# A change to a kernel

A Trainium2 kernel in raw Bass. Each change is traced through the code before it is run; then its result is given, and at the end why.

## The inputs

From the reference program:

~~~python
D_MODEL = 2048
BATCH = 1
SEQ = 512
DEPTH = 1
HEAD_DIM = 128
D_MIX = D_MODEL
N_HEADS_A = 8
N_KV_A = 2
N_HEADS_B = 8
N_KV_B = 2
D_FF = 4 * D_MODEL
D_PLE = 256
GRID_W = 64
BLOCK_Q = 128
WINDOW = 128
N_BUCKETS = 32
MAX_DISTANCE = 128
ROPE_THETA = 10000.0
EPS = 1e-6
NEG_INF = -1e30
Q_A = N_HEADS_A * HEAD_DIM
KV_A = N_KV_A * HEAD_DIM
Q_B = N_HEADS_B * HEAD_DIM
KV_B = N_KV_B * HEAD_DIM
D_IN_PROJ = Q_A + 2 * KV_A + Q_B + 2 * KV_B
kernel_name = "hybrid_axial_window_sink_encoder_layer"
_drawn_inputs = setup_inputs
def setup_inputs(seed: int = 0) -> dict:
    key = jax.random.key(seed)
    ks = jax.random.split(key, 20)
    f32 = jnp.float32
    def nrm(k, shape, scale):
        return jax.random.normal(k, shape, f32) * scale
    def gain(k, shape):
        return 1.0 + 0.02 * jax.random.normal(k, shape, f32)
    return {
        "x": nrm(ks[0], (BATCH, SEQ, D_MODEL), 1.0),
        "p": nrm(ks[1], (DEPTH, BATCH, SEQ, D_PLE), 1.0),
        "attn_norm_g": gain(ks[2], (DEPTH, D_MODEL)),
        "w_in": nrm(ks[3], (DEPTH, D_MODEL, D_IN_PROJ), D_MODEL ** -0.5),
        "q_norm_g": gain(ks[4], (DEPTH, HEAD_DIM)),
        "k_norm_g": gain(ks[5], (DEPTH, HEAD_DIM)),
        "sink_logits": nrm(ks[6], (DEPTH, N_HEADS_B), 1.0),
        "w_out": nrm(ks[7], (DEPTH, D_MIX, D_MODEL), D_MIX ** -0.5),
        "mlp_norm_g": gain(ks[8], (DEPTH, D_MODEL)),
        "w_up": nrm(ks[9], (DEPTH, D_MODEL, D_FF), D_MODEL ** -0.5),
        "w_down": nrm(ks[10], (DEPTH, D_FF, D_MODEL), D_FF ** -0.5),
        "ple_w": nrm(ks[11], (DEPTH, D_PLE, D_MODEL), D_PLE ** -0.5),
        "ple_norm_g": gain(ks[12], (DEPTH, D_MODEL)),
        "gate_norm_g": gain(ks[13], (DEPTH, D_MODEL)),
        "w_gate": nrm(ks[14], (DEPTH, D_MODEL, D_MODEL), D_MODEL ** -0.5),
        "rel_bias_table": nrm(ks[15], (N_BUCKETS, N_HEADS_B), 0.5),
        "final_norm_g": gain(ks[16], (D_MODEL,)),
    }
def setup_inputs(seed=0):
    import zlib
    import numpy as np
    out = dict(_drawn_inputs(seed))
    spreads = {}
    factors = {'attn_norm_g': 8.0,
     'q_norm_g': 8.0,
     'k_norm_g': 8.0,
     'sink_logits': 8.0,
     'mlp_norm_g': 9.494,
     'ple_norm_g': 200.0,
     'gate_norm_g': 173.267,
     'final_norm_g': 24.68}
    for name, (base, spread) in spreads.items():
        noise = np.random.default_rng([zlib.crc32(name.encode()), seed]).standard_normal(out[name].shape)
        drawn = base * np.exp(spread * noise) if base else spread * noise
        out[name] = __import__('jax').numpy.asarray(drawn.astype(out[name].dtype))
    for name, factor in factors.items():
        out[name] = (out[name] * factor).astype(out[name].dtype)
    return out
~~~

## The kernel

This version passes the check below. Parts that the changes do not touch are left out, as marked.

~~~python
import concourse.bass as bass
from concourse import mybir
from contextlib import ExitStack
P = 128
SEQ, D, FF, D_PLE, HD = 512, 2048, 8192, 256, 128
TT = SEQ // P
KT = D // P
COLS = 512
CB = D // COLS
HEADS, KVH = 8, 2
GQ = HEADS // KVH
QW, KW = HEADS * HD, KVH * HD
BUCKETS, WINDOW = 32, 128
EPS = 1e-6
SCALE = HD ** -0.5
SLAB = 4
RAW_SLOTS, SPLIT_SLOTS = 8, 4
AHEAD = SPLIT_SLOTS
CHUNK = 2048
CHUNKS = FF // CHUNK
IN_COLS = [0, COLS, QW, 2 * QW + 2 * KW, QW + 2 * KW, QW + 2 * KW + COLS]
U_IN = 0
U_OUT = U_IN + 6 * KT
U_MLP = U_OUT + CB * KT
U_GATE = U_MLP + CHUNKS * 2 * CB * KT
U_PLE = U_GATE + KT
U_GATE1 = U_PLE + CB * (D_PLE // P)
G_OUT = 6
G_MLP = G_OUT + CB
G_PLE = G_MLP + CHUNKS * 2 * CB
HEAD_GROUPS = [(0, 4), (4, HEADS), (HEADS, HEADS + KVH)]
N_ATTN, N_MLP, N_GATE, N_PLE, N_FINAL = range(5)
def fill():
    gaps = [("start", n) for n in range(4)] + [(t, n) for t in range(2 * HEADS) for n in range(4)]
    plan, at = {}, 0
    for first, units, n in ((U_IN + 4 * KT, 6, 4), (U_IN + 4 * KT + 6, 10, 16), (U_IN + 5 * KT, 16, 24), (U_OUT, 14, 24)):
        quarters = [(first + q // 4, (first + q // 4) % KT, q % 4) for q in range(4 * units)]
        for i in range(n):
            plan[gaps[at + i]] = quarters[len(quarters) * i // n:len(quarters) * (i + 1) // n]
        at += n
    return plan
FILL = fill()
FILLED_OUT = 14
RAW_HEADS = 10
Q_OF_B_ENDS = [next(g for g in FILL if U_IN + n * KT + KT - 1 in [u for u, _, j in FILL[g] if j == 3]) for n in (4, 5)]
MOVES = {(5, 1): 0, (5, 3): 1, (6, 1): 2, (6, 3): 3, (7, 1): 4, (7, 3): 5, (8, 1): 6, (8, 3): 7, (9, 3): 8, (10, 3): 9}
def units_of(gap):
    return [u for u, _, j in FILL[gap] if j == 3]
REL0, PITCH = 2 * P - 1, 512
def build(nc, x, p, attn_norm_g, w_in, q_norm_g, k_norm_g, sink_logits, w_out, mlp_norm_g, w_up, w_down,
          ple_w, ple_norm_g, gate_norm_g, w_gate, rel_bias_table, final_norm_g,
          c_ident, c_cos, c_sin, c_onehot, c_mask, out):
    f32, f32r, bf16 = mybir.dt.float32, mybir.dt.float32r, mybir.dt.bfloat16
    ALU, ACT, AX = mybir.AluOpType, mybir.ActivationFunctionType, mybir.AxisListType
    ds = bass.ds
    w_in_v = w_in[0].rearrange("(k p) n -> p k n", p=P)
    w_out_v = w_out[0].rearrange("(k p) n -> p k n", p=P)
    w_up_v = w_up[0].rearrange("(k p) n -> p k n", p=P)
    w_down_v = w_down[0].rearrange("(k p) n -> p k n", p=P)
    w_gate_v = w_gate[0].rearrange("(k p) n -> p k n", p=P)
    ple_v = ple_w[0].rearrange("(k p) n -> p k n", p=P)
    x_v = x[0].rearrange("(t p) d -> p t d", p=P)
    out_v = out[0].rearrange("(t p) d -> p t d", p=P)
    p_v = p[0, 0].rearrange("(t p) d -> p t d", p=P)
    bias_scratch = nc.dram_tensor("bias_scratch", (HEADS, P * PITCH), f32, kind="Internal").ap()
    ctx = ExitStack()
    with ctx:
        def sem(name):
            return ctx.enter_context(nc.semaphore(name))
        base = -(-nc.sbuf_base // 32) * 32
        arena = nc.sbuf_usable_end - base
        ctx.enter_context(nc.sbuf_tensor("arena", [P, arena // 32 * 32 - 32], mybir.dt.uint8))
        place = [base]
        def sb(name, shape, dt, at=None):
            size = 2 if dt == bf16 else 4
            for n in shape[1:]:
                size *= n
            if at is None:
                at = place[0]
                place[0] += -(-size // 32) * 32
            assert at + size <= nc.sbuf_usable_end, (name, at + size)
            return nc.alloc_sbuf_tensor_at(name, shape, dt, offset=at)
        raw = sb("raw", [P, RAW_SLOTS, COLS], f32)
        w_hi = sb("w_hi", [P, SPLIT_SLOTS, COLS], f32r)
        w_lo = sb("w_lo", [P, SPLIT_SLOTS, COLS], f32r)
        A = place[0]
        act_hi = sb("act_hi", [P, KT, SEQ], f32r)
        act_lo = sb("act_lo", [P, KT, SEQ], f32r)
        H = place[0]
        h = sb("h", [P, TT, D], f32)
        R = place[0]
# ... lines 92 to 138 left out
        o += 2 * PITCH * 4
        assert o <= R + 2 * KT * SEQ * 4
        mid_hi = sb("mid_hi", [P, KT, SEQ], f32r, at=R)
        mid_lo = sb("mid_lo", [P, KT, SEQ], f32r, at=R + KT * SEQ * 4)
        def raw_out(t):
            return qk_tok[:, :, t * HD:(t + 1) * HD]
        def wide_tile(a):
            return a.rearrange("p (t n) -> p t n", t=TT)
        e = sb("e", [P, TT, D], f32, at=A)
        ple_gain = sb("ple_gain", [P, D], f32, at=A + TT * D * 4)
        final_gain = sb("final_gain", [P, D], f32, at=A + (TT + 1) * D * 4)
        p_hi = sb("p_hi", [P, D_PLE // P, SEQ], f32r, at=A + (TT + 2) * D * 4)
        p_lo = sb("p_lo", [P, D_PLE // P, SEQ], f32r, at=A + (TT + 2) * D * 4 + 2 * SEQ * 4)
        p_tok = sb("p_tok", [P, TT, D_PLE], f32, at=A + (TT + 2) * D * 4 + 4 * SEQ * 4)
        bank = ctx.enter_context(nc.psum_tensor("bank", [P, 8, COLS], f32))
        slab_in = [sem("slab_in0"), sem("slab_in1")]
        split_hi, split_lo = sem("split_hi"), sem("split_lo")
        unit_used = sem("unit_used")
        bank_read = sem("bank_read")
        x_in = [sem(f"x_in{j}") for j in range(CB)]
        x_again = [sem(f"x_again{j}") for j in range(TT)]
        consts_in = {n: sem(f"{n}_in") for n in ("ident", "cos", "sin", "attn_g", "mlp_g", "gate_g", "q_g", "k_g", "sink",
                                                   "onehot", "table", "mask")}
        ready = sem("ready")
        tr_done = sem("tr_done")
        tr_hi, tr_lo = sem("tr_hi"), sem("tr_lo")
        sumsq_done = sem("sumsq_done")
        pool_step = sem("pool_step")
        rstd_ready = sem("rstd_ready")
        diag_ready = sem("diag_ready")
        row_mm, row_ready = sem("row_mm"), sem("row_ready")
        bias_mm, bias_sum, bias_out = sem("bias_mm"), sem("bias_sum"), sem("bias_out")
        bias_in = [sem("bias_in0"), sem("bias_in1")]
        v_hi_done, temp_full, k_hi_done, kb_ready = sem("v_hi_done"), sem("temp_full"), sem("k_hi_done"), sem("kb_ready")
        sq_ready, head_sum, head_norm = sem("sq_ready"), sem("head_sum"), sem("head_norm")
        gained, rope_step = sem("gained"), sem("rope_step")
# ... lines 175 to 192 left out
        block = ctx.enter_context(nc.Block())
        def band(n):
            return max(n - 1, 0), min(n + 2, TT)
        @block.sync
        def _(sp):
            def slab(s, parity, src, known):
                if not known or s >= 2:
                    sp.wait_ge(split_lo, SLAB * (s - 1))
                sp.dma_start(raw[:, parity * SLAB:(parity + 1) * SLAB, :], src).then_inc(slab_in[parity], 16)
            def group(s, src, col, known=False, row=0):
                for q in range(KT // SLAB):
                    slab(s + q, q % 2, src[:, ds(row + q * SLAB, SLAB), ds(col, COLS)], known)
            sp.dma_start(ident[:, :], c_ident).then_inc(consts_in["ident"], 16)
            sp.dma_start(norm_g[:, 0, :], attn_norm_g).then_inc(consts_in["attn_g"], 16)
            for b in range(CB):
                sp.dma_start(h[:, :, b * COLS:(b + 1) * COLS], x_v[:, :, b * COLS:(b + 1) * COLS]).then_inc(x_in[b], 16)
                if b < 2:
                    slab(b, b, w_in_v[:, b * SLAB:(b + 1) * SLAB, 0:COLS], True)
            for s in range(2, CB):
                slab(s, s % 2, w_in_v[:, s * SLAB:(s + 1) * SLAB, 0:COLS], True)
            for g, col in enumerate(IN_COLS):
                if g:
                    group(g * CB, w_in_v, col, known=True)
            with sp.Fori(0, CB) as g:
                group(U_OUT // SLAB + g * CB, w_out_v, g * COLS)
            with sp.Fori(0, CHUNKS) as c:
                with sp.Fori(0, CB) as g:
                    group(U_MLP // SLAB + c * (2 * CB * CB) + g * CB, w_up_v, c * CHUNK + g * COLS)
                with sp.Fori(0, CB) as g:
                    group(U_MLP // SLAB + CB * CB + c * (2 * CB * CB) + g * CB, w_down_v, g * COLS, row=c * KT)
            group(U_GATE // SLAB, w_gate_v, 0)
            for s in range(2):
                sp.wait_ge(split_lo, SLAB * (U_PLE // SLAB + s - 1))
                for b in range(2):
                    half = raw[:, s * SLAB + 2 * b:s * SLAB + 2 * b + 2, :]
                    col = (2 * s + b) * COLS
                    sp.dma_start(half, ple_v[:, :, col:col + COLS]).then_inc(slab_in[s], 16)
            with sp.Fori(1, CB) as g:
                group(U_GATE1 // SLAB - CB + g * CB, w_gate_v, g * COLS)
            for j in range(TT):
                sp.wait_ge(normed_out[j], 2)
                sp.dma_start(out_v[:, j, :], h[:, j, :]).then_inc(stored, 16)
            sp.wait_ge(stored, 16 * TT)
        @block.gpsimd
        def _(pool):
# ... lines 238 to 253 left out
            def step(instruction):
                instruction.then_inc(pool_step, 1)
                steps[0] += 1
                pool.wait_ge(pool_step, steps[0])
            def to_rstd(dst, src, n, power):
                step(pool.tensor_scalar(dst, src, 1.0 / n, EPS, ALU.mult, ALU.add))
                pool.wait_ge(ready, 2)
                return pool.tensor_tensor(dst, dst, power, ALU.pow)
            def norm_stats(which):
                pool.wait_ge(sumsq_done, CB * TT * (which + 1))
                part = [sumsq[:, which, q, :] for q in range(CB)]
                for q in range(1, CB):
                    step(pool.tensor_tensor(part[0], part[0], part[q], ALU.add))
                to_rstd(rstd[:, which, :], part[0], D, half_power[:, 0, :]).then_inc(rstd_ready, 1)
            def diagonals(which):
                pool.wait_ge(rstd_ready, which + 1)
                pool.wait_ge(consts_in["ident"], 16)
                for j in range(TT):
                    pool.tensor_scalar(temp[:, 0, j * P:(j + 1) * P], ident[:, :], rstd[:, which, j:j + 1], 1.0,
                                       ALU.mult, ALU.mult).then_inc(diag_ready, 1)
            norm_stats(N_ATTN)
            diagonals(N_ATTN)
            for g, (c0, c1) in enumerate(HEAD_GROUPS):
                nh, cols = c1 - c0, slice(c0 * HD, c1 * HD)
                if g:
                    pool.wait_ge(head_sum, g)
                for j in range(TT):
                    pool.wait_ge(bank_read, 4 * g + j + 1)
                    pool.tensor_tensor(squares[:, j, 0:nh * HD], qk_tok[:, j, cols], qk_tok[:, j, cols], ALU.mult).then_inc(sq_ready, 1)
                pool.wait_ge(head_sum, g + 1)
                to_rstd(head_rstd[:, :, c0:c1], head_sumsq[:, :, c0:c1], HD, half_power[:, :, 0:nh]).then_inc(head_norm, 1)
# ... lines 285 to 288 left out
                    def wide(t, a):
                        return t[:, j, a * HD // 4:(a + 1) * HD // 4].unsqueeze(1).unsqueeze(1).to_broadcast([P, nh, 2, HD // 4])
# ... lines 291 to 322 left out
            for n in range(TT * (CB - 1)):
                pool.wait_ge(sumsq_done, CB * TT * N_FINAL + n + 1)
                j, cols = n % TT, slice(n // TT * COLS, (n // TT + 1) * COLS)
                pool.tensor_tensor(h[:, j, cols], h[:, j, cols], final_gain[:, cols], ALU.mult).then_inc(h_gained, 1)
            part = sumsq[:, N_FINAL, 0, :]
            for q in range(1, CB - 1):
# ... lines 329 to 335 left out
        def _(pe):
            def three(out_, a, b, start, stop, skip=False):
                (ah, al), (bh, bl) = a, b
                pe.matmul(out_, ah, bh, start=start, stop=False, skip_group_check=skip)
                pe.matmul(out_, ah, bl, start=False, stop=False, skip_group_check=skip)
                return pe.matmul(out_, al, bh, start=False, stop=stop, skip_group_check=skip)
            def weights(slot, a=0, b=COLS):
                return w_hi[:, slot, a:b], w_lo[:, slot, a:b]
            def acts(k, a=0, b=SEQ):
                return act_hi[:, k, a:b], act_lo[:, k, a:b]
            def mids(k, a=0, b=SEQ):
                return mid_hi[:, k, a:b], mid_lo[:, k, a:b]
            def unit(u, k, multiply):
                pe.wait_ge(split_lo, u + (k + 1))
                multiply(k, k % SPLIT_SLOTS).then_inc(unit_used, 1)
            def token_bank(b0, k, slot, j, source):
                return three(bank[:, b0 + j, :], source(k, j * P, (j + 1) * P), weights(slot), k == 0, k == KT - 1)
            def feature_bank(b0, k, slot, j, source):
                return three(bank[:, b0 + j, :], weights(slot, j * P, (j + 1) * P), source(k), k == 0, k == KT - 1)
            def token_major(b0, source, bank_wait=None):
                def multiply(k, slot):
                    for j in range(TT):
                        if bank_wait and k == 0:
                            bank_wait(j)
                        last = token_bank(b0, k, slot, j, source)
                    return last
                return multiply
            def feature_major(b0, source):
                def multiply(k, slot):
                    for j in range(COLS // P):
                        last = feature_bank(b0, k, slot, j, source)
                    return last
                return multiply
            def kv_of_b(b0):
                def multiply(k, slot):
                    for j in range(KVH):
                        feature_bank(b0, k, slot, j, acts)
                    for j in range(TT):
                        last = three(bank[:, b0 + 2 + j // 2, (j % 2) * KW:(j % 2 + 1) * KW], acts(k, j * P, (j + 1) * P),
                                     weights(slot, KW, 2 * KW), k == 0 and j % 2 == 0, k == KT - 1 and j % 2 == 1, skip=True)
                    return last
                return multiply
            def group(u, multiply, hooks=None):
                for k in range(KT):
                    if hooks and k in hooks:
                        hooks[k]()
                    unit(u, k, multiply)
            def transpose_tile(f, b0):
                for j in range(TT):
                    last = pe.transpose(bank[:, b0 + f % 4, j * P:(j + 1) * P], h[:, j, f * P:(f + 1) * P], ident[:, :])
                last.then_inc(tr_done, 1)
            def transpose_x(b):
                pe.wait_ge(x_in[b], 16)
                pe.wait_ge(consts_in["ident"], 16)
                for f in range(4 * b, 4 * b + 4):
                    if f >= 4:
                        pe.wait_ge(tr_lo, f - 3)
                    transpose_tile(f, 4)
            def transpose_h(q, g, b0):
                def hook():
                    pe.wait_ge(bank_read, 4 * (g + 1))
                    for f in range(4 * q, 4 * q + 4):
                        transpose_tile(f, b0)
                return hook
            def rstd_to_row(turn):
                pe.wait_ge(tr_lo, (turn + 1) * KT)
                pe.wait_ge(diag_ready, TT * (turn + 1))
                pe.wait_ge(ready, 1)
                for j in range(TT):
                    last = pe.matmul(bank[:, 4, j * P:(j + 1) * P], ones[:, :], temp[:, 0, j * P:(j + 1) * P], start=True, stop=True)
                last.then_inc(row_mm, 1)
            transpose_x(0)
            transpose_x(1)
            for b in range(CB):
                for k in range(4 * b, 4 * b + 4):
                    if k == KT - 1:
                        rstd_to_row(0)
                    if k == 4 * b:
                        pe.wait_ge(tr_lo, 4 * b + 4)
                    unit(U_IN, k, token_major(0, acts))
                if b + 2 < CB:
                    transpose_x(b + 2)
            pe.wait_ge(row_ready, 1)
            group(U_IN + KT, token_major(4, acts))
            def bias_rows_mm():
                pe.wait_ge(bank_read, 8)
                pe.wait_ge(consts_in["table"], 16)
                pe.wait_ge(consts_in["onehot"], 16)
                pe.matmul(bank[0:HEADS, 4, :], table[:, :], onehot[:, :], start=True, stop=True).then_inc(bias_mm, 1)
            pe.wait_ge(bank_read, 4)
            group(U_IN + 2 * KT, token_major(0, acts), {8: bias_rows_mm})
            pe.wait_ge(bank_read, 8)
            pe.wait_ge(bias_sum, 1)
            group(U_IN + 3 * KT, kv_of_b(4))
            pe.wait_ge(bank_read, 12)
            def fill(gap):
                for u, k, j in FILL[gap]:
                    if j == 0:
                        pe.wait_ge(split_lo, u + 1)
                        if u >= U_OUT:
                            pe.wait_ge(o_lo_done, k + 1)
                    if k == 0 and u > U_IN + 4 * KT:
                        pe.wait_ge(bank_read, 4 * (u // KT - 1) + j + 1)
                    if u >= U_OUT:
                        last = token_bank(0, k, k % SPLIT_SLOTS, j, acts)
                    else:
                        last = feature_bank(0, k, k % SPLIT_SLOTS, j, acts)
                    if j == 3:
                        last.then_inc(unit_used, 1)
            def transpose_qk(c, to):
                for j in range(TT):
                    last = pe.transpose(bank[:, to, j * P:(j + 1) * P], qk_tok[:, j, c * HD:(c + 1) * HD], ident[:, :])
                return last
            def scores(t, n):
                is_b = t >= HEADS
                tiles = TT * t + n
                if n == 0 and t < HEADS or t == 0:
                    pe.wait_ge(qt_ready, t + 1)
                if n == 0 and is_b:
# ... lines 455 to 458 left out
                if 2 <= tiles <= TT * HEADS + 1:
                    pe.wait_ge(exp_done, tiles - 1)
                elif tiles > TT * HEADS + 1:
                    pe.wait_ge(biased, tiles - 1 - TT * HEADS)
                khi, klo = (kb_hi, kb_lo) if is_b else (ka_hi, ka_lo)
                kv = t % HEADS // GQ
                lo, hi = band(n) if is_b else (0, TT)
                three(bank[:, 4 + n % 2, 0:(hi - lo) * P], (qt_hi[:, t % 2, n * P:(n + 1) * P], qt_lo[:, t % 2, n * P:(n + 1) * P]),
                      (khi[:, kv, lo * P:hi * P], klo[:, kv, lo * P:hi * P]), True, True).then_inc(scored, 1)
            def transpose_probs(t, m):
                is_b = t >= HEADS
                if TT * t + m:
                    pe.wait_ge(pt_lo_done, TT * t + m)
                if m == 0 and t + 1 < HEADS:
                    pe.wait_ge(qt_ready, t + 2)
                lo, hi = band(m) if is_b else (0, TT)
                pe.wait_ge(normed, TT * t + hi)
                for n in range(lo, hi):
                    k = m - band(n)[0] if is_b else m
                    last = pe.transpose(bank[:, 6, n * P:(n + 1) * P], probs[:, t % 2, n, k * P:(k + 1) * P], ident[:, :])
                last.then_inc(pt_done, 1)
            def apply_probs(t, m):
                is_b = t >= HEADS
                pe.wait_ge(pt_lo_done, TT * t + m + 1)
                if m == 0:
                    if t > RAW_HEADS:
                        pe.wait_ge(o_lo_done, t)
                    elif t:
                        pe.wait_ge(o_raw_done, t)
                lo, hi = band(m) if is_b else (0, TT)
                col = (KW if is_b else 0) + t % HEADS // GQ * HD
                last = three(bank[:, 7, lo * P:hi * P], (v_hi[:, m, col:col + HD], v_lo[:, m, col:col + HD]),
# ... lines 491 to 534 left out
            group(U_OUT + KT, token_major(4, acts), {8: transpose_h(0, G_OUT, 0)})
            pe.wait_ge(tr_lo, KT + 4)
            group(U_OUT + 2 * KT, token_major(0, acts), {8: transpose_h(1, G_OUT + 1, 4)})
            pe.wait_ge(tr_lo, KT + 8)
            group(U_OUT + 3 * KT, token_major(4, acts), {8: transpose_h(2, G_OUT + 2, 0)})
            pe.wait_ge(tr_lo, KT + 12)
            group(U_MLP, feature_major(0, mids), {8: transpose_h(3, G_OUT + 3, 4), 12: lambda: pe.wait_ge(tr_lo, 2 * KT),
                                                  15: lambda: rstd_to_row(1)})
            pe.wait_ge(row_ready, 2)
            group(U_MLP + KT, feature_major(4, mids))
            def up_pair(g):
                pe.wait_ge(bank_read, g * 4 - 4)
                group(g * KT, feature_major(0, mids))
                pe.wait_ge(bank_read, g * 4)
                group(g * KT + KT, feature_major(4, mids))
            def hidden_hooks(c):
                return {k: (lambda k=k: pe.wait_ge(hid_done, c * KT + (k + 4))) for k in range(0, KT, 4)}
            def down_pair(g, c):
                pe.wait_ge(bank_read, g * 4 - 4)
                group(g * KT, token_major(0, acts), hidden_hooks(c))
                pe.wait_ge(bank_read, g * 4)
                group(g * KT + KT, token_major(4, acts))
# ... lines 557 to 563 left out
            pe.wait_ge(bank_read, 4 * (G_PLE - 5))
            group(u, token_major(0, acts), hidden_hooks(CHUNKS - 1))
            pe.wait_ge(bank_read, 4 * (G_PLE - 4))
            group(u + KT, token_major(4, acts), {8: transpose_h(0, G_PLE - 4, 0)})
            pe.wait_ge(tr_lo, 2 * KT + 4)
            group(u + 2 * KT, token_major(0, acts), {8: transpose_h(1, G_PLE - 3, 4)})
            pe.wait_ge(tr_lo, 2 * KT + 8)
            group(u + 3 * KT, token_major(4, acts), {8: transpose_h(2, G_PLE - 2, 0)})
            def transpose_p():
                pe.wait_ge(tr_lo, 3 * KT)
                pe.wait_ge(p_in, 16)
                for k in range(D_PLE // P):
                    for j in range(TT):
                        last = pe.transpose(bank[:, 6 + k, j * P:(j + 1) * P], p_tok[:, j, k * P:(k + 1) * P], ident[:, :])
                    last.then_inc(p_tr, 1)
            pe.wait_ge(tr_lo, 2 * KT + 12)
            group(U_GATE, token_major(0, mids), {8: transpose_h(3, G_PLE - 1, 4), 12: lambda: pe.wait_ge(tr_lo, 3 * KT),
                                                 13: transpose_p})
            pe.wait_ge(p_ready, D_PLE // P)
            for n in range(CB):
                for k in range(D_PLE // P):
# ... lines 585 to 593 left out
                    last.then_inc(unit_used, 1)
            group(U_GATE1, token_major(4, mids, lambda j: pe.wait_ge(bank_read, 4 * (G_PLE + CB - 1) + j + 1)))
            group(U_GATE1 + KT, token_major(0, mids, lambda j: pe.wait_ge(sig_done, j + 1)))
            u = U_GATE1 + 2 * KT
            for k in range(KT - SPLIT_SLOTS):
                unit(u, k, token_major(4, mids, lambda j: pe.wait_ge(sig_done, TT + j + 1)))
            pe.wait_ge(split_lo, u + KT)
            for j in range(TT):
# ... lines 602 to 605 left out
        def _(act):
            def split(u, k):
                known = isinstance(u, int)
                if k % SLAB == 0:
                    parity = (k // SLAB) % 2
                    late = 16 if known and u + k >= U_PLE else 0
                    act.wait_ge(slab_in[parity], 2 * (u + (k - SLAB * parity + 2 * SLAB)) + late)
                if not known or u + k >= SPLIT_SLOTS:
                    act.wait_ge(unit_used, u + (k - SPLIT_SLOTS + 1))
                act.activation(w_hi[:, k % SPLIT_SLOTS, :], raw[:, k % RAW_SLOTS, :], ACT.Copy).then_inc(split_hi, 1)
            def splits(u, a, b):
                for k in range(a, b):
                    split(u, k)
            def rest(u):
                splits(u, AHEAD, KT + AHEAD)
            def split_block(stage, b, b0):
                dst = mid_hi if stage else act_hi
                for f in range(4 * b, 4 * b + 4):
                    act.wait_ge(tr_done, stage * KT + f + 1)
                    act.activation(dst[:, f, :], bank[:, b0 + f % 4, :], ACT.Copy, scale=norm_g[:, stage, f:f + 1]).then_inc(tr_hi, 1)
            def sum_squares(which, q, src, js=range(TT)):
                for j in js:
                    n = CB * TT * which + TT * q + j
                    if n:
                        act.wait_ge(sumsq_done, n)
                    act.activation(junk[:, :], src[:, j, q * COLS:(q + 1) * COLS], ACT.Square,
                                   accum_out=sumsq[:, which, q, j:j + 1]).then_inc(sumsq_done, 1)
            def copy_row(turn):
                act.wait_ge(row_mm, turn + 1)
                act.activation(rstd_row[:, :], bank[:, 4, :], ACT.Copy).then_inc(row_ready, 1)
            splits(0, 0, 2)
            act.wait_ge(consts_in["attn_g"], 16)
            split_block(0, 0, 4)
            splits(0, 2, 4)
            split_block(0, 1, 4)
            sum_squares(N_ATTN, 0, h)
            splits(0, 4, 8)
            split_block(0, 2, 4)
            sum_squares(N_ATTN, 1, h)
            splits(0, 8, 10)
            sum_squares(N_ATTN, 2, h)
            splits(0, 10, 12)
            split_block(0, 3, 4)
            sum_squares(N_ATTN, 3, h)
            splits(0, 12, 16)
            copy_row(0)
            splits(U_IN + KT, 0, AHEAD)
            rest(U_IN + KT)
            rest(U_IN + 2 * KT)
            act.wait_ge(unit_used, 3 * KT)
            act.wait_ge(rstd_ready, 1)
            for j in range(TT):
                act.activation(v_hi[:, j, 0:KW], bank[:, j, KW:2 * KW], ACT.Copy, scale=rstd[:, N_ATTN, j:j + 1]).then_inc(v_hi_done, 1)
            rest(U_IN + 3 * KT)
            act.wait_ge(unit_used, 4 * KT)
            for j in range(TT):
# ... lines 662 to 666 left out
            def fill(gap):
                for u in units_of(gap):
                    split(0, u + AHEAD)
                if gap in MOVES:
                    move_out(MOVES[gap])
            def load_bias(hb):
                first = REL0 - P
                src = bias_scratch[hb, first:first + P * (PITCH - 1)].rearrange("(r l) -> r l", l=PITCH - 1)
                act.dma_start(bias[:, hb % 2, :], src[:, 0:3 * P]).then_inc(bias_in[hb % 2], 16)
            def q_hi(t):
                if t >= 2:
                    act.wait_ge(scored, TT * (t - 1))
                if t < HEADS:
                    act.wait_ge(q_tr, t + 1)
                    src = bank[:, 5 if t == 0 else 6, :]
                else:
                    act.wait_ge(bank_read, 4 * (5 + (t - HEADS) // 4))
                    src = qb_raw[:, t - HEADS, :]
                act.activation(qt_hi[:, t % 2, :], src, ACT.Copy).then_inc(qt_hi_done, 1)
# ... lines 686 to 701 left out
            def probs_hi(t, m):
                act.wait_ge(pt_done, TT * t + m + 1)
                if TT * t + m >= 2:
                    act.wait_ge(pv_done, TT * t + m - 1)
                lo, hi = band(m) if t >= HEADS else (0, TT)
                act.activation(pt_hi[:, m % 2, lo * P:hi * P], bank[:, 6, lo * P:hi * P], ACT.Copy).then_inc(pt_hi_done, 1)
            def out_hi(t):
                act.wait_ge(pv_done, TT * (t + 1))
                if t < RAW_HEADS:
                    act.activation(raw_out(t), wide_tile(bank[:, 7, :]), ACT.Copy).then_inc(o_raw_done, 1)
                else:
                    act.activation(act_hi[:, t, :], bank[:, 7, :], ACT.Copy).then_inc(o_hi_done, 1)
            def move_out(t):
                act.wait_ge(unit_used, U_IN + 5 * KT + t + 1)
                act.wait_ge(o_raw_done, t + 1)
                act.activation(wide_tile(act_hi[:, t, :]), raw_out(t), ACT.Copy).then_inc(o_hi_done, 1)
# ... lines 718 to 735 left out
            for t in range(2 * HEADS):
# ... lines 737 to 759 left out
                for j in {2 * HEADS - 2: (0, 1, 2), 2 * HEADS - 1: (3,)}.get(t, ()):
# ... lines 761 to 763 left out
                    if j == TT - 1:
                        act.wait_ge(pt_done, TT * 2 * HEADS)
                    act.dma_start(h[:, j, :], x_v[:, j, :]).then_inc(x_again[j], 16)
                fill((t, 3))
            out_hi(2 * HEADS - 1)
            splits(U_OUT, FILLED_OUT + AHEAD, KT + AHEAD)
            def with_block(u, stage, which, q, g, b0, parts=(12,)):
                splits(u, AHEAD, 12)
                split_block(stage, q, b0)
                act.wait_ge(bank_read, 4 * (g + 1))
                sum_squares(which, q, h)
                splits(u, 12, KT)
# ... lines 776 to 782 left out
            def up_after(g, first, tile_):
                for j in range(4):
                    act.wait_ge(bank_read, g * 4 + (j + 1))
                    act.activation(temp[:, j % 2, :], temp[:, j % 2, :], ACT.Square).then_inc(square_done, 1)
                    act.wait_ge(square_done, first + (j + 1))
                    act.activation(act_hi[:, ds(tile_ + j, 1), :].rearrange("p a n -> p (a n)"), temp[:, j % 2, :],
                                   ACT.Copy).then_inc(hid_hi_done, 1)
# ... lines 790 to 815 left out
            def normalise(j):
                act.wait_ge(rstd_ready, N_FINAL + j + 1)
                act.wait_ge(h_gained, TT * (CB - 1))
                act.activation(h[:, j, 0:D // 2], h[:, j, 0:D // 2], ACT.Copy, scale=rstd[:, N_FINAL, j:j + 1]).then_inc(normed_out[j], 1)
            def gate_block(g):
                for j in range(TT + 1):
                    n = TT * g + j
                    if j < TT:
                        if g == CB - 1:
                            act.wait_ge(last_mm, j + 1)
                        else:
                            act.wait_ge(unit_used, U_GATE + KT if g == 0 else U_GATE1 + KT * g)
                        if n >= 2:
                            act.wait_ge(h_done, n - 1)
# ... lines 830 to 847 left out
        def _(dve):
            def f(a):
                return a.bitcast(f32)
            def split(u, k):
                dve.wait_ge(split_hi, u + (k + 1))
                hi = w_hi[:, k % SPLIT_SLOTS, :]
                dve.tensor_tensor(w_lo[:, k % SPLIT_SLOTS, :], raw[:, k % RAW_SLOTS, :], f(hi), ALU.subtract).then_inc(split_lo, 1)
            def splits(u, a, b):
                for k in range(a, b):
                    split(u, k)
            def rest(u):
                splits(u, AHEAD, KT + AHEAD)
            def split_block(stage, b, b0):
                hi, lo = (mid_hi, mid_lo) if stage else (act_hi, act_lo)
                for t in range(4 * b, 4 * b + 4):
                    dve.wait_ge(tr_hi, stage * KT + t + 1)
                    dve.scalar_tensor_tensor(lo[:, t, :], bank[:, b0 + t % 4, :], norm_g[:, stage, t:t + 1], f(hi[:, t, :]),
                                             op0=ALU.mult, op1=ALU.subtract).then_inc(tr_lo, 1)
            splits(0, 0, 2)
            split_block(0, 0, 4)
            splits(0, 2, 4)
            split_block(0, 1, 4)
            splits(0, 4, 8)
            split_block(0, 2, 4)
            splits(0, 8, 12)
            split_block(0, 3, 4)
            splits(0, 12, KT + AHEAD)
            dve.wait_ge(rstd_ready, 1)
            def q_of_a(g, b0):
                dve.wait_ge(unit_used, KT * (g + 1))
                for j in range(TT):
                    dve.tensor_scalar(qk_tok[:, j, g * COLS:(g + 1) * COLS], bank[:, b0 + j, :], rstd[:, N_ATTN, j:j + 1], None,
                                      ALU.mult).then_inc(bank_read, 1)
            def head_sums(g):
                c0, c1 = HEAD_GROUPS[g]
                dve.wait_ge(sq_ready, TT * (g + 1))
                dve.tensor_reduce(head_sumsq[:, :, c0:c1], squares[:, :, 0:(c1 - c0) * HD].rearrange("p t (c d) -> p t c d", d=HD),
                                  axis=AX.X, op=ALU.add).then_inc(head_sum, 1)
            def gain(j, c):
                part = qk_tok[:, j, c * HD:(c + 1) * HD]
                dve.scalar_tensor_tensor(part, part, head_rstd[:, j, c:c + 1], qk_gain[:, 1 if c >= HEADS else 0, :],
                                         op0=ALU.mult, op1=ALU.mult).then_inc(gained, 1)
            def rest_with_heads(u, g):
                heads = [(j, c) for j in range(TT) for c in range(*HEAD_GROUPS[g])]
                for k in range(AHEAD, KT + AHEAD):
                    split(u, k)
# ... lines 894 to 903 left out
                    if k >= 11:
                        for j, c in heads[4 * (k - 11):4 * (k - 10)]:
                            gain(j, c)
            q_of_a(0, 0)
            rest_with_heads(U_IN + KT, 0)
            q_of_a(1, 4)
            rest_with_heads(U_IN + 2 * KT, 1)
            for j in range(TT):
                dve.wait_ge(v_hi_done, j + 1)
                dve.tensor_scalar(qk_tok[:, j, QW:QW + KW], bank[:, j, 0:KW], rstd[:, N_ATTN, j:j + 1], None, ALU.mult)
                dve.scalar_tensor_tensor(v_lo[:, j, 0:KW], bank[:, j, KW:2 * KW], rstd[:, N_ATTN, j:j + 1], f(v_hi[:, j, 0:KW]),
                                         op0=ALU.mult, op1=ALU.subtract).then_inc(bank_read, 1)
            rest_with_heads(U_IN + 3 * KT, 2)
            dve.wait_ge(unit_used, 4 * KT)
            dve.wait_ge(row_ready, 1)
            for j in range(KVH):
                dve.tensor_tensor(temp[:, j, :], bank[:, 4 + j, :], rstd_row[:, :], ALU.mult).then_inc(temp_full, 1)
            for j in range(TT):
                dve.wait_ge(v_hi_done, TT + 2 * (j // 2 + 1))
                dve.scalar_tensor_tensor(v_lo[:, j, KW:2 * KW], bank[:, 6 + j // 2, (j % 2) * KW:(j % 2 + 1) * KW],
                                         rstd[:, N_ATTN, j:j + 1], f(v_hi[:, j, KW:2 * KW]), op0=ALU.mult,
                                         op1=ALU.subtract).then_inc(bank_read, 1)
            for j in range(KVH):
                dve.wait_ge(k_hi_done, j + 1)
                dve.tensor_tensor(kb_lo[:, j, :], temp[:, j, :], f(kb_hi[:, j, :]), ALU.subtract).then_inc(kb_ready, 1)
            def q_of_b(g):
                dve.wait_ge(unit_used, KT * (g + 1))
                for j in range(4):
                    dve.tensor_tensor(qb_raw[:, 4 * (g - 4) + j, :], bank[:, j, :], rstd_row[:, :], ALU.mult).then_inc(bank_read, 1)
            def fill(gap):
                for u in units_of(gap):
                    split(0, u + AHEAD)
                if gap in MOVES:
                    move_out(MOVES[gap])
            def move_out(k):
                out_lo(k, raw_out(k), wide_tile)
            def q_lo(t):
                dve.wait_ge(qt_hi_done, t + 1)
                src = qb_raw[:, t - HEADS, :] if t >= HEADS else bank[:, 5 if t == 0 else 6, :]
                dve.tensor_tensor(qt_lo[:, t % 2, :], src, f(qt_hi[:, t % 2, :]), ALU.subtract).then_inc(qt_ready, 1)
            def find_max(t, pair):
                s, tiles = t % 2, (2 * pair, 2 * pair + 1)
                src = {n: bank[:, 4 + n % 2, :] for n in tiles}
                if t >= HEADS:
                    for n in tiles:
                        dve.wait_ge(scored, TT * t + n + 1)
                        if n == 0:
                            dve.wait_ge(bias_in[s], 16 * ((t - HEADS) // 2 + 1))
                            dve.wait_ge(pt_done, TT * (t - 1))
                        lo, hi = band(n)
                        w, b0 = (hi - lo) * P, (lo - (n - 1)) * P
                        src[n] = probs[:, s, n, 0:w]
                        dve.scalar_tensor_tensor(src[n], bank[:, 4 + n % 2, 0:w], SCALE, bias[:, s, b0:b0 + w],
                                                 op0=ALU.mult, op1=ALU.add).then_inc(biased, 1)
                for n in tiles:
                    if t >= HEADS:
                        dve.wait_ge(biased, TT * (t - HEADS) + n + 1)
                    else:
                        dve.wait_ge(scored, TT * t + n + 1)
                    dve.tensor_reduce(row_max[:, s, n:n + 1], src[n], axis=AX.X, op=ALU.max).then_inc(max_done, 1)
            def negate(t, pair):
                dve.wait_ge(max_done, TT * t + 2 * (pair + 1))
                dst, src = (a[:, t % 2, 2 * pair:2 * pair + 2] for a in (neg_max, row_max))
                if t >= HEADS:
                    dve.tensor_scalar(dst, src, sink[:, t - HEADS:t - HEADS + 1], -1.0, ALU.max, ALU.mult).then_inc(neg_max_done, 1)
                else:
                    dve.tensor_scalar(dst, src, -SCALE, None, ALU.mult).then_inc(neg_max_done, 1)
            def invert(t, pair):
                dve.wait_ge(exp_done, TT * t + 2 * (pair + 1))
                dst, src, den, sink_ = (a[:, t % 2, 2 * pair:2 * pair + 2] for a in (row_inv, row_sum, row_den, sink_exp))
                if t >= HEADS:
                    n = 2 * (t - HEADS) + pair + 1
                    dve.wait_ge(sink_exp_done, n)
                    dve.tensor_tensor(den, src, sink_, ALU.add).then_inc(den_done, 1)
                    dve.wait_ge(den_done, n)
                    src = den
                dve.reciprocal(dst, src).then_inc(inv_done, 1)
            def probs_lo(t, m):
                dve.wait_ge(pt_hi_done, TT * t + m + 1)
                lo, hi = band(m) if t >= HEADS else (0, TT)
                cols = slice(lo * P, hi * P)
                dve.tensor_tensor(pt_lo[:, m % 2, cols], bank[:, 6, cols], f(pt_hi[:, m % 2, cols]), ALU.subtract).then_inc(pt_lo_done, 1)
            def out_lo(t, src, view):
                dve.wait_ge(o_hi_done, t + 1)
                dve.tensor_tensor(view(act_lo[:, t, :]), src, view(f(act_hi[:, t, :])), ALU.subtract).then_inc(o_lo_done, 1)
# ... lines 989 to 995 left out
            find_max(0, 0)
            negate(0, 0)
            q_lo(1)
            fill(("start", 2))
            invert(0, 0)
            find_max(0, 1)
            negate(0, 1)
            fill(("start", 3))
            dve.wait_ge(consts_in["sink"], 16)
            invert(0, 1)
            for t in range(2 * HEADS):
                has_next = t + 1 < 2 * HEADS
                if has_next:
                    find_max(t + 1, 0)
                    negate(t + 1, 0)
                probs_lo(t, 0)
                fill((t, 0))
                if t > RAW_HEADS:
                    out_lo(t - 1, bank[:, 7, :], lambda a: a)
                probs_lo(t, 1)
                if has_next:
                    invert(t + 1, 0)
                if HEADS <= t + 2 < 2 * HEADS:
                    q_lo(t + 2)
                fill((t, 1))
                probs_lo(t, 2)
                if has_next:
                    find_max(t + 1, 1)
                    negate(t + 1, 1)
                probs_lo(t, 3)
                fill((t, 2))
                if has_next:
                    invert(t + 1, 1)
                if t + 2 < HEADS:
                    q_lo(t + 2)
                fill((t, 3))
                if (t, 3) in Q_OF_B_ENDS:
                    q_of_b(4 + Q_OF_B_ENDS.index((t, 3)))
            out_lo(2 * HEADS - 1, bank[:, 7, :], lambda a: a)
            splits(U_OUT, FILLED_OUT + AHEAD, KT + AHEAD)
            def add_to_h(g, col, b0):
                dve.wait_ge(unit_used, g * KT + KT)
                for j in range(TT):
                    part = h[:, j, ds(col, COLS)]
                    dve.tensor_tensor(part, bank[:, b0 + j, :], part, ALU.add).then_inc(bank_read, 1)
            def with_block(u, stage, q, b0):
                splits(u, AHEAD, 12)
                split_block(stage, q, b0)
                splits(u, 12, KT + AHEAD)
            for j in range(TT):
                dve.wait_ge(x_again[j], 16)
            for q in range(CB):
                add_to_h(G_OUT + q, q * COLS, 4 * (q % 2))
                with_block(U_OUT + (q + 1) * KT, 1, q, 4 * (q % 2))
            def up_after(g, first, tile_, b0):
                dve.wait_ge(unit_used, g * KT + KT)
                def relu(j):
                    if not isinstance(first, int) or first + j >= 2:
                        dve.wait_ge(hid_done, first + (j - 1))
                    dve.scalar_tensor_tensor(temp[:, j % 2, :], bank[:, b0 + j, :], 0.0, rstd_row[:, :],
                                             op0=ALU.max, op1=ALU.mult).then_inc(bank_read, 1)
                def lo(j):
                    dve.wait_ge(hid_hi_done, first + (j + 1))
                    dst, hi_ = (a[:, ds(tile_ + j, 1), :].rearrange("p a n -> p (a n)") for a in (act_lo, act_hi))
                    dve.tensor_tensor(dst, temp[:, j % 2, :], f(hi_), ALU.subtract).then_inc(hid_done, 1)
# ... lines 1061 to 1096 left out
            for n in range(CB):
                split(U_PLE, 4 + 2 * n)
                for j in range(TT):
                    if j < TT - 1:
                        dve.wait_ge(e_mm, (TT - 1) * n + j + 1)
                    else:
                        dve.wait_ge(unit_used, U_PLE + 2 * (n + 1))
                    dve.tensor_copy(e[:, j, n * COLS:(n + 1) * COLS], bank[:, 4 + j, :]).then_inc(bank_read, 1)
                split(U_PLE, 5 + 2 * n)
            def norm_e(g):
                cols = slice(g * COLS, (g + 1) * COLS)
                for j in range(TT):
                    dve.scalar_tensor_tensor(e[:, j, cols], e[:, j, cols], rstd[:, N_PLE, j:j + 1], ple_gain[:, cols],
                                             op0=ALU.mult, op1=ALU.mult).then_inc(e_ready, 1)
            def gate_block(g):
                cols = slice(g * COLS, (g + 1) * COLS)
                dve.wait_ge(e_ready, TT * (g + 1))
                for j in range(TT + 1):
                    n = TT * g + j
                    if j < TT:
                        dve.wait_ge(sig_done, n + 1)
                        dve.tensor_tensor(temp[:, j % 2, :], temp[:, j % 2, :], e[:, j, cols], ALU.mult).then_inc(gated, 1)
                        dve.wait_ge(gated, n + 1)
                        dve.tensor_tensor(h[:, j, cols], h[:, j, cols], temp[:, j % 2, :], ALU.add).then_inc(h_done, 1)
                    if j and g == CB - 1:
                        dve.wait_ge(sumsq_done, CB * TT * N_FINAL + n)
                        dve.tensor_tensor(h[:, j - 1, cols], h[:, j - 1, cols], final_gain[:, cols], ALU.mult).then_inc(h_gained_last, 1)
                        if j > 1:
                            normalise(j - 2)
                if g == CB - 1:
                    normalise(TT - 1)
            def normalise(j):
                dve.wait_ge(rstd_ready, N_FINAL + j + 1)
                dve.wait_ge(h_gained, TT * (CB - 1))
                dve.wait_ge(h_gained_last, j + 1)
                dve.tensor_scalar(h[:, j, D // 2:D], h[:, j, D // 2:D], rstd[:, N_FINAL, j:j + 1], None, ALU.mult).then_inc(normed_out[j], 1)
# ... lines 1133 to 1149 left out
_INS = ["x", "p", "attn_norm_g", "w_in", "q_norm_g", "k_norm_g", "sink_logits", "w_out", "mlp_norm_g", "w_up", "w_down",
# ... lines 1151 to 1153 left out
    seq, grid, half, theta = 512, 64, 64, 10000.0
# ... lines 1155 to 1168 left out
def kernel(**inputs):
# ... lines 1170 to 1175 left out
    for name, a in [(n, inputs[n]) for n in _INS] + list(_constants().items()):
# ... lines 1177 to 1180 left out
        args.append(nc.dram_tensor(f"in_{name}", a.shape, mybir.dt.from_np(a.dtype), kind="ExternalInput").ap())
    args.append(nc.dram_tensor("out_0", (1, SEQ, D), mybir.dt.float32, kind="ExternalOutput").ap())
# ... lines 1183 to 1186 left out
~~~

## The check

Each version is built for the chip and then run in the instruction-level simulator with its race detector on. The run must end, and the outputs must be finite and agree with the reference within bounds. A version can fail by a data race, a semaphore race, a deadlock, NaN or inf, wrong values, a read of memory that it has not written, or a refusal by the build. The simulator fills memory that was never written with NaN and refuses most reads of bytes that still belong to an earlier tile.

## Change 1, to the kernel above

~~~diff
--- before.py
+++ after.py
@@ -42,7 +42,8 @@
 FILL = fill()
 FILLED_OUT = 14
 RAW_HEADS = 10
-Q_OF_B_ENDS = [next(g for g in FILL if U_IN + n * KT + KT - 1 in [u for u, _, j in FILL[g] if j == 3]) for n in (4, 5)]
+Q_OF_B_ENDS = [next(g[0] for g in FILL if U_IN + n * KT + KT - 1 in [u for u, _, j in FILL[g] if j == 3]) for n in (4, 5)]
+assert all(U_IN + n * KT + KT - 1 in [u for u, _, j in FILL[t, 3]] for n, t in zip((4, 5), Q_OF_B_ENDS))
 MOVES = {(5, 1): 0, (5, 3): 1, (6, 1): 2, (6, 3): 3, (7, 1): 4, (7, 3): 5, (8, 1): 6, (8, 3): 7, (9, 3): 8, (10, 3): 9}
 def units_of(gap):
     return [u for u, _, j in FILL[gap] if j == 3]
@@ -205,7 +206,9 @@
             sp.dma_start(ident[:, :], c_ident).then_inc(consts_in["ident"], 16)
             sp.dma_start(norm_g[:, 0, :], attn_norm_g).then_inc(consts_in["attn_g"], 16)
             for b in range(CB):
-                sp.dma_start(h[:, :, b * COLS:(b + 1) * COLS], x_v[:, :, b * COLS:(b + 1) * COLS]).then_inc(x_in[b], 16)
+                for half in range(2 if b == 0 else 1):
+                    cols = slice(half * 2 * P, half * 2 * P + 2 * P) if b == 0 else slice(b * COLS, (b + 1) * COLS)
+                    sp.dma_start(h[:, :, cols], x_v[:, :, cols]).then_inc(x_in[b], 16)
                 if b < 2:
                     slab(b, b, w_in_v[:, b * SLAB:(b + 1) * SLAB, 0:COLS], True)
             for s in range(2, CB):
@@ -388,6 +391,8 @@
                 pe.wait_ge(x_in[b], 16)
                 pe.wait_ge(consts_in["ident"], 16)
                 for f in range(4 * b, 4 * b + 4):
+                    if f == 2:
+                        pe.wait_ge(x_in[0], 32)
                     if f >= 4:
                         pe.wait_ge(tr_lo, f - 3)
                     transpose_tile(f, 4)
@@ -405,16 +410,16 @@
                     last = pe.matmul(bank[:, 4, j * P:(j + 1) * P], ones[:, :], temp[:, 0, j * P:(j + 1) * P], start=True, stop=True)
                 last.then_inc(row_mm, 1)
             transpose_x(0)
-            transpose_x(1)
-            for b in range(CB):
-                for k in range(4 * b, 4 * b + 4):
-                    if k == KT - 1:
-                        rstd_to_row(0)
-                    if k == 4 * b:
-                        pe.wait_ge(tr_lo, 4 * b + 4)
-                    unit(U_IN, k, token_major(0, acts))
-                if b + 2 < CB:
-                    transpose_x(b + 2)
+            for k in range(KT):
+                if k == KT - 1:
+                    rstd_to_row(0)
+                if k < 4:
+                    pe.wait_ge(tr_lo, k + 1)
+                elif k % 4 == 0:
+                    pe.wait_ge(tr_lo, k + 4)
+                unit(U_IN, k, token_major(0, acts))
+                if k in (0, 3, 7):
+                    transpose_x((k + 5) // 4)
             pe.wait_ge(row_ready, 1)
             group(U_IN + KT, token_major(4, acts))
             def bias_rows_mm():
@@ -633,10 +638,9 @@
             def copy_row(turn):
                 act.wait_ge(row_mm, turn + 1)
                 act.activation(rstd_row[:, :], bank[:, 4, :], ACT.Copy).then_inc(row_ready, 1)
-            splits(0, 0, 2)
             act.wait_ge(consts_in["attn_g"], 16)
             split_block(0, 0, 4)
-            splits(0, 2, 4)
+            splits(0, 0, 4)
             split_block(0, 1, 4)
             sum_squares(N_ATTN, 0, h)
             splits(0, 4, 8)
@@ -863,9 +867,8 @@
                     dve.wait_ge(tr_hi, stage * KT + t + 1)
                     dve.scalar_tensor_tensor(lo[:, t, :], bank[:, b0 + t % 4, :], norm_g[:, stage, t:t + 1], f(hi[:, t, :]),
                                              op0=ALU.mult, op1=ALU.subtract).then_inc(tr_lo, 1)
-            splits(0, 0, 2)
             split_block(0, 0, 4)
-            splits(0, 2, 4)
+            splits(0, 0, 4)
             split_block(0, 1, 4)
             splits(0, 4, 8)
             split_block(0, 2, 4)
@@ -926,9 +929,9 @@
             for j in range(KVH):
                 dve.wait_ge(k_hi_done, j + 1)
                 dve.tensor_tensor(kb_lo[:, j, :], temp[:, j, :], f(kb_hi[:, j, :]), ALU.subtract).then_inc(kb_ready, 1)
-            def q_of_b(g):
+            def q_of_b(g, heads):
                 dve.wait_ge(unit_used, KT * (g + 1))
-                for j in range(4):
+                for j in heads:
                     dve.tensor_tensor(qb_raw[:, 4 * (g - 4) + j, :], bank[:, j, :], rstd_row[:, :], ALU.mult).then_inc(bank_read, 1)
             def fill(gap):
                 for u in units_of(gap):
@@ -1008,6 +1011,8 @@
                 if has_next:
                     find_max(t + 1, 0)
                     negate(t + 1, 0)
+                if t - 1 in Q_OF_B_ENDS:
+                    q_of_b(4 + Q_OF_B_ENDS.index(t - 1), (2, 3))
                 probs_lo(t, 0)
                 fill((t, 0))
                 if t > RAW_HEADS:
@@ -1029,8 +1034,8 @@
                 if t + 2 < HEADS:
                     q_lo(t + 2)
                 fill((t, 3))
-                if (t, 3) in Q_OF_B_ENDS:
-                    q_of_b(4 + Q_OF_B_ENDS.index((t, 3)))
+                if t in Q_OF_B_ENDS:
+                    q_of_b(4 + Q_OF_B_ENDS.index(t), (0, 1))
             out_lo(2 * HEADS - 1, bank[:, 7, :], lambda a: a)
             splits(U_OUT, FILLED_OUT + AHEAD, KT + AHEAD)
             def add_to_h(g, col, b0):
~~~

### Trace

1. The hunks, in order.
 - `Q_OF_B_ENDS` now holds t values, and an assert is added.
 - The load of x block 0 becomes two DMAs into `h` columns 0-255 and 256-511, both incrementing `x_in[0]`.
 - `transpose_x` gains `x_in[0]` >= 32 at f == 2.
 - The PE loop over the first 16 units is re-interleaved with `transpose_x(1..3)` (banks 0-3 and 4-7, `tr_lo`).
 - ACT and DVE do `split_block(0, 0, 4)` before splits 0-3.
 - `q_of_b` is cut into heads (0, 1) at the end of t and heads (2, 3) in t+1 (banks 0-3, `bank_read`, `qb_raw`).

2. `Q_OF_B_ENDS`. The gaps number 4 + 64. The first plan takes gaps 0-3, the second 16 gaps 4-19, so unit 79 ends in gap 19, which is (3, 3). The third takes 20-43, so unit 95 ends in (9, 3). The list is [3, 9] and the assert looks in `FILL[3, 3]` and `FILL[9, 3]`, which hold 79 and 95. It holds.

3. The x DMAs. The loop runs twice for b == 0: columns 0-255, then 256-511. Each is `sp.dma_start(h[:, :, cols], x_v[:, :, cols]).then_inc(x_in[b], 16)`. No wait on the sync engine stands between the two, so both are in flight together on one semaphore. For b = 1, 2, 3 there is one DMA and one increment of 16, as before.

4. The waits on `x_in[0]`. `transpose_x(0)` begins with `pe.wait_ge(x_in[b], 16)`, then transposes f = 0 and f = 1 from columns 0-255, and only at f == 2 executes `pe.wait_ge(x_in[0], 32)`. Question: does 16 mean that the first half has landed? The Trainium skill's DMA page says that a DMA's increment is made by up to 16 engines that finish independently, that completion is not FIFO per issuing engine, and that with two DMAs in flight sharing one semaphore a wait for the first 16 can pass before the first has fully landed, because the second's early completions fill the count. Here the total is 32 and the wait is for 16. Some +1s of the second DMA can stand in for missing ones of the first, and even a whole completion of the second could meet it. Nothing ties the value 16 to the first DMA. The wait can be met by different increments.

5. Is that pattern closed anywhere else, by contrast? `stored` receives four DMAs and is waited for at `16 * TT`, the total. The two PLE halves per `slab_in[s]` are waited for with `late` = 16 added, again the total. `slab_in[parity]` otherwise has its next DMA behind `sp.wait_ge(split_lo, SLAB * (s - 1))`, so the previous one was consumed. `x_in[0]` >= 32 is a total and safe; `x_in[0]` >= 16 is the only intermediate value. The consequence on data is that transposes f = 0, 1 may read `h` columns still being written, which is the same fault seen from memory.

6. PE order. Now: transpose f = 0-3, unit 0, f = 4-7, units 1-3, f = 8-11, units 4-7, f = 12-15, units 8-15. `(k + 5) // 4` at k = 0, 3, 7 gives 1, 2, 3. Unit 0 waits `tr_lo` 1 and `split_lo` 1. ACT does block 0 (`tr_done` 1-4), then splits 0-3, which have no `unit_used` wait since u + k < 4. DVE follows the same order, so `split_lo` reaches 4 and `tr_lo` 4 without needing unit 0. No cycle there.

7. Next trips. f = 4 waits `tr_lo` 1, f = 7 waits 4: met. ACT block 1 wants `tr_done` 5-8, issued after unit 0. Splits 4-7 want `unit_used` 1-4 from units 0-3, which need only `tr_lo` <= 4 and `split_lo` <= 4. Unit 4 waits `tr_lo` 8, from DVE block 1, before DVE's splits 4-7. Block 2 wants `tr_done` 9-12, after unit 3. Splits 8-11 want `unit_used` 5-8, from units 4-7. Block 3 wants `tr_done` 13-16, after unit 7. Unit 12 waits `tr_lo` 16, and k = 15 runs `rstd_to_row(0)` with `tr_lo` 16 on bank 4. All progress.

8. Operands of units. Unit k reads `act_hi[:, k]` and `act_lo[:, k]`; `tr_lo` >= k + 1 for k < 4 covers both, since `tr_lo` follows `tr_hi`. Units write banks 0-3, transposes banks 4-7, and each reuse of a transpose bank waits `tr_lo` f - 3. ACT's `sum_squares(N_ATTN, 0, h)` reads columns 0-511 after block 1, whose `tr_done` 5-8 follow the PE's `x_in[0]` >= 32. That read is ordered.

9. sync engine: slab 2 waits `split_lo` 4, which DVE reaches in its first splits. The move of splits behind `split_block` adds the wait for `attn_g` ahead of them, whose DMA is issued before everything but ident. That closes.

10. `q_of_b` split. At the end of t = 3 heads 0, 1 give `bank_read` 17, 18; in t = 4, after `find_max(5, 0)` and `negate(5, 0)`, heads 2, 3 give 19, 20. PE fill of the third plan: gap (4, 0) holds quarters 0-1 (64 // 24 = 2), waits 17 and 18; gap (4, 1) holds quarters 2-4, so j = 2, 3 wait 19 and 20. DVE's late half stands before `probs_lo(4, 0)`. Its own predecessor needs scores of t = 5, n = 0, 1. The PE main loop lies in lines left out, so the exact place of those scores is not shown; that they do not follow fill (4, 1) is plausible, not printed.

11. Second end, t = 9 and 10. Values 21, 22, then 23, 24 in t = 10. U_OUT's gap (10, 0) holds quarters 0-1 (56 // 24 = 2) and waits 21, 22; gap (10, 1) quarters 2-3 wait 23, 24. `q_hi(12)` waits `bank_read` 24 and `q_lo(12)` is emitted in t = 10 after `probs_lo(10, 1)`, behind the second half. ACT's call site is left out.

12. PSUM during the late halves: DVE reads banks 2, 3 while PE may write banks 0, 1 in gap (4, 0); those are different banks. Banks 2, 3 are rewritten only behind 19, 20. `rstd_row` is not rewritten until the second `copy_row`. No conflict is printed.

13. Weighing. The interleaving, the splits and `q_of_b` hold as far as printed. The `x_in[0]` >= 16 wait with two unordered DMAs on one semaphore is there on every schedule and lies among the first instructions of the PE. The forecast is a semaphore race reported at that wait; a deadlock from left-out lines is a distant second.

Verdict before the run: it fails with a semaphore race (chance of passing: 5 in 100).

### Result

The version failed with a semaphore race.

~~~text
SemaphoreRace: PE (I-864) waits for semaphore $106 x_in0 >= 16, which can be met by SP (I-109) (incremented it to 16) and also by SP (I-110) (incremented it to 32): on hardware the wait may pass after either.
~~~

## Trying a fix

Trace step 4 found it. PE (I-864) is the `x_in[0]` >= 16 wait in `transpose_x(0)`. I-109 and I-110 are the two half loads counted on $106, to 16 and 32. A repair can give each half in flight its own semaphore; serialising them would end their overlap.

~~~diff
--- before.py
+++ after.py
@@ -157,5 +157,5 @@
         unit_used = sem("unit_used")
         bank_read = sem("bank_read")
-        x_in = [sem(f"x_in{j}") for j in range(CB)]
+        x_in = [sem(f"x_in{j}") for j in range(CB + 1)]
         x_again = [sem(f"x_again{j}") for j in range(TT)]
         consts_in = {n: sem(f"{n}_in") for n in ("ident", "cos", "sin", "attn_g", "mlp_g", "gate_g", "q_g", "k_g", "sink",
@@ -209,5 +209,5 @@
                 for half in range(2 if b == 0 else 1):
                     cols = slice(half * 2 * P, half * 2 * P + 2 * P) if b == 0 else slice(b * COLS, (b + 1) * COLS)
-                    sp.dma_start(h[:, :, cols], x_v[:, :, cols]).then_inc(x_in[b], 16)
+                    sp.dma_start(h[:, :, cols], x_v[:, :, cols]).then_inc(x_in[CB if half else b], 16)
                 if b < 2:
                     slab(b, b, w_in_v[:, b * SLAB:(b + 1) * SLAB, 0:COLS], True)
@@ -393,5 +393,5 @@
                 for f in range(4 * b, 4 * b + 4):
                     if f == 2:
-                        pe.wait_ge(x_in[0], 32)
+                        pe.wait_ge(x_in[CB], 16)
                     if f >= 4:
                         pe.wait_ge(tr_lo, f - 3)
~~~

Each of the five semaphores now receives one DMA, so 16 is its total and names that transfer alone. PE waits for the second half before f == 2, and ACT's `sum_squares(N_ATTN, 0, h)` stays behind it through `tr_done`. One more semaphore is taken, a small risk. A left-out user of `x_in`, or the place of the scores beside the split `q_of_b`, could still show a second fault; both look unlikely. Chance of passing: 87 in 100.

The patched version passed the check.

The run confirms that the patched version passes; it was not run on a chip. The patch cures the fault: each half load now has a semaphore of its own, and nothing is serialised for it. It gives up no part of the change, at the price of one more semaphore. A semaphore for each half was not the only possible repair: a wait for the total, `x_in[0]` >= 32, before f == 0 would also be met only by both DMAs, but then f = 0 and 1 would have to wait for the second half too. The printed lines show no other place to mend. The forecast's doubts, a left-out user of `x_in` and the place of the scores, were guesses and did not come true.

## Why change 1 failed

A DMA's 16 is a sum over engines that finish independently, so with two DMAs in flight on one semaphore the later one's increments can fill the earlier one's count; that rule is in the Trainium skill's DMA page. Before the change one DMA fed each `x_in[b]`, so 16 was the total. A chip could be harmed: transposes f = 0 and 1 could read bytes of `h` that have not landed. That outcome is not run.

The trace in hindsight. The forecast was right. Step 4 decided it, by asking whether the value 16 belongs to the first DMA, and step 5 set it against waits for a total such as `16 * TT`. Steps 10 and 11 rested partly on left-out lines: the place of the scores of t = 5 (called plausible) and ACT's call site for `q_hi`. The patched version keeps the re-interleaved PE loop, the moved splits and the halved `q_of_b`, so in the simulator those doubts are settled as harmless.

To carry over. To carry over, when one DMA is split into two that are in flight together, check every wait on their shared semaphore: a value below the total names neither half, so give a consumer of one half a semaphore for that half alone or a wait for the total.
